# Rework of the final RMS-norm tail: hand-off from the last expert's combine matmuls, square sums, mean and weighting

A Trainium2 kernel in raw Bass, reviewed for correctness before it was run.

## The reference

~~~python
import jax, jax.numpy as jnp
from jax import lax
import numpy as np
D_MODEL = 1024
BATCH = 1
SEQ = 256
DEPTH = 1
GRID_W = 64
EPS = 1e-6
GLA_HEADS = 4
GLA_DK = 64
GLA_DV = 128
GLA_RANK = 16
GLA_NORMALIZER = 16.0
GLA_CHUNK = 64
ATT_HEADS = 8
ATT_KV_HEADS = 2
ATT_DH = 64
Q_BLOCK = 128
ROPE_THETA = 10000.0
N_EXPERTS = 32
TOP_K = 4
D_FF = D_MODEL
SWIGLU_ALPHA = 1.702
SWIGLU_LIMIT = 7.0
EXPERT_BLOCK = 256
GLA_QK = GLA_HEADS * GLA_DK
GLA_V = GLA_HEADS * GLA_DV
ATT_Q = ATT_HEADS * ATT_DH
ATT_KV = ATT_KV_HEADS * ATT_DH
D_MIX = GLA_V + ATT_Q
IN_SPLITS = (GLA_QK, GLA_QK, GLA_V, GLA_V, GLA_RANK, GLA_RANK, ATT_Q, ATT_KV, ATT_KV)
D_IN = GLA_QK * 2 + GLA_V * 2 + GLA_RANK * 2 + ATT_Q + ATT_KV * 2
kernel_name = "hybrid_gla_axialgqa_moe_encoder"
def rms_norm(x, g):
    xf = x.astype(jnp.float32)
    y = xf * lax.rsqrt(jnp.mean(xf * xf, axis=-1, keepdims=True) + EPS)
    return (y * g.astype(jnp.float32)).astype(x.dtype)
def split_cols(z, sizes):
    out, o = [], 0
    for s in sizes:
        out.append(z[..., o:o + s])
        o += s
    return out
def gla_chunked(q, k, v, g, strict):
    B, H, S, DK = q.shape
    DV = v.shape[-1]
    C = GLA_CHUNK
    N = S // C
    qf = q.astype(jnp.float32).reshape(B, H, N, C, DK)
    kf = k.astype(jnp.float32).reshape(B, H, N, C, DK)
    vf = v.astype(jnp.float32).reshape(B, H, N, C, DV)
    b = jnp.cumsum(g.astype(jnp.float32).reshape(B, H, N, C, DK), axis=3)
    b_last = b[:, :, :, C - 1:C]
    b_mid = b[:, :, :, C // 2 - 1:C // 2]
    scores = jnp.einsum('bhnid,bhnjd->bhnij', qf * jnp.exp(b - b_mid), kf * jnp.exp(b_mid - b))
    pos = jnp.arange(C)
    mask = (pos[:, None] > pos[None, :]) if strict else (pos[:, None] >= pos[None, :])
    scores = jnp.where(mask, scores, 0.0)
    o_intra = jnp.einsum('bhnij,bhnjv->bhniv', scores, vf)
    delta = jnp.einsum('bhncd,bhncv->bhndv', kf * jnp.exp(b_last - b), vf)
    decay = jnp.exp(b_last[:, :, :, 0])
    def step(state, inp):
        d, dl = inp
        return d[..., None] * state + dl, state
    s0 = jnp.zeros((B, H, DK, DV), jnp.float32)
    _, s_prev = lax.scan(step, s0, (jnp.moveaxis(decay, 2, 0), jnp.moveaxis(delta, 2, 0)))
    s_prev = jnp.moveaxis(s_prev, 0, 2)
    o_inter = jnp.einsum('bhncd,bhndv->bhncv', qf * jnp.exp(b), s_prev)
    return (o_intra + o_inter).reshape(B, H, S, DV)
def gla_group(q, k, v, r, zf, zb, w_gf, b_gf, w_gb, b_gb, head_g):
    B, S, _ = q.shape
    def heads(t, d):
        return t.reshape(B, S, GLA_HEADS, d).transpose(0, 2, 1, 3)
    g_fwd = jax.nn.log_sigmoid((zf @ w_gf + b_gf).astype(jnp.float32)) / GLA_NORMALIZER
    g_bwd = jax.nn.log_sigmoid((zb @ w_gb + b_gb).astype(jnp.float32)) / GLA_NORMALIZER
    qh = heads(q, GLA_DK) * (GLA_DK ** -0.5)
    kh = heads(k, GLA_DK)
    vh = heads(v, GLA_DV)
    o_f = gla_chunked(qh, kh, vh, heads(g_fwd, GLA_DK), strict=False)
    flip = lambda t: jnp.flip(t, axis=2)
    o_b = flip(gla_chunked(flip(qh), flip(kh), flip(vh), flip(heads(g_bwd, GLA_DK)), strict=True))
    o = rms_norm(o_f + o_b, head_g)
    o = o.transpose(0, 2, 1, 3).reshape(B, S, GLA_V)
    return (o * jax.nn.silu(r.astype(jnp.float32))).astype(q.dtype)
def rope_1d(x, pos):
    half = x.shape[-1] // 2
    inv = ROPE_THETA ** (-jnp.arange(half, dtype=jnp.float32) / half)
    ang = pos.astype(jnp.float32)[:, None] * inv[None, :]
    cos = jnp.cos(ang)[:, None, :]
    sin = jnp.sin(ang)[:, None, :]
    x1, x2 = x[..., :half], x[..., half:]
    return jnp.concatenate([x1 * cos - x2 * sin, x2 * cos + x1 * sin], axis=-1)
def axial_rope(x, row_pos, col_pos):
    h = x.shape[-1] // 2
    return jnp.concatenate([rope_1d(x[..., :h], row_pos), rope_1d(x[..., h:], col_pos)], axis=-1)
def gqa_group(q, k, v, q_g, k_g, row_pos, col_pos):
    B, S, _ = q.shape
    G = ATT_HEADS // ATT_KV_HEADS
    NB = S // Q_BLOCK
    qh = q.reshape(B, S, ATT_HEADS, ATT_DH)
    kh = k.reshape(B, S, ATT_KV_HEADS, ATT_DH)
    vh = v.reshape(B, S, ATT_KV_HEADS, ATT_DH)
    qf = axial_rope(rms_norm(qh, q_g).astype(jnp.float32), row_pos, col_pos) * (ATT_DH ** -0.5)
    kf = axial_rope(rms_norm(kh, k_g).astype(jnp.float32), row_pos, col_pos)
    qb = qf.reshape(B, NB, Q_BLOCK, ATT_KV_HEADS, G, ATT_DH).transpose(1, 0, 3, 4, 2, 5)
    kf = kf.transpose(0, 2, 1, 3)
    vf = vh.astype(jnp.float32).transpose(0, 2, 1, 3)
    def attend(q_blk):
        s = jnp.einsum('bkgqd,bksd->bkgqs', q_blk, kf)
        p = jax.nn.softmax(s, axis=-1)
        return jnp.einsum('bkgqs,bksd->bkgqd', p, vf)
    o = lax.map(attend, qb)
    o = o.transpose(1, 0, 4, 2, 3, 5).reshape(B, S, ATT_Q)
    return o.astype(q.dtype)
def moe_ffn(x, w_router, b_router, w1, b1, w2, b2):
    B, S, D = x.shape
    xt = x.reshape(-1, D)
    T = xt.shape[0]
    A = T * TOP_K
    logits = (xt @ w_router + b_router).astype(jnp.float32)
    top_val, top_idx = lax.top_k(logits, TOP_K)
    gates = jax.nn.softmax(top_val, axis=-1)
    flat_e = top_idx.reshape(-1)
    order = jnp.argsort(flat_e)
    sorted_e = flat_e[order]
    tok_sorted = order // TOP_K
    gate_sorted = gates.reshape(-1)[order]
    counts = jnp.bincount(flat_e, length=N_EXPERTS).astype(jnp.int32)
    padded = ((counts + EXPERT_BLOCK - 1) // EXPERT_BLOCK) * EXPERT_BLOCK
    starts_sorted = jnp.cumsum(counts) - counts
    pad_ends = jnp.cumsum(padded)
    starts_pad = pad_ends - padded
    dest = starts_pad[sorted_e] + (jnp.arange(A, dtype=jnp.int32) - starts_sorted[sorted_e])
    P = ((A + EXPERT_BLOCK - 1) // EXPERT_BLOCK) * EXPERT_BLOCK + N_EXPERTS * EXPERT_BLOCK
    n_blocks = P // EXPERT_BLOCK
    buf = jnp.zeros((P, D), xt.dtype).at[dest].set(xt[tok_sorted])
    block_start = jnp.arange(n_blocks, dtype=jnp.int32) * EXPERT_BLOCK
    block_expert = jnp.minimum(jnp.searchsorted(pad_ends, block_start, side='right'), N_EXPERTS - 1)
    def expert_block(args):
        xb, e = args
        h = (xb @ w1[e] + b1[e]).astype(jnp.float32)
        h_glu = jnp.minimum(h[:, :D_FF], SWIGLU_LIMIT)
        h_lin = jnp.clip(h[:, D_FF:], -SWIGLU_LIMIT, SWIGLU_LIMIT)
        act = (h_glu * jax.nn.sigmoid(SWIGLU_ALPHA * h_glu) * (h_lin + 1.0)).astype(xb.dtype)
        return act @ w2[e] + b2[e]
    yb = lax.map(expert_block, (buf.reshape(n_blocks, EXPERT_BLOCK, D), block_expert))
    y_assign = yb.reshape(P, D)[dest].astype(jnp.float32) * gate_sorted[:, None]
    y = jax.ops.segment_sum(y_assign, tok_sorted, num_segments=T)
    return y.reshape(B, S, D).astype(x.dtype)
def setup_inputs(seed: int = 0) -> dict:
    key = jax.random.key(seed)
    ks = jax.random.split(key, 20)
    f32 = jnp.float32
    L = DEPTH
    def nrm(k, shape, scale):
        return jax.random.normal(k, shape, f32) * scale
    def gain(k, shape):
        return 1.0 + 0.05 * jax.random.normal(k, shape, f32)
    return {
        "x": nrm(ks[0], (BATCH, SEQ, D_MODEL), 1.0),
        "mix_norm_g": gain(ks[1], (L, D_MODEL)),
        "w_in": nrm(ks[2], (L, D_MODEL, D_IN), D_MODEL ** -0.5),
        "w_gate_f": nrm(ks[3], (L, GLA_RANK, GLA_QK), GLA_RANK ** -0.5),
        "b_gate_f": nrm(ks[4], (L, GLA_QK), 0.1),
        "w_gate_b": nrm(ks[5], (L, GLA_RANK, GLA_QK), GLA_RANK ** -0.5),
        "b_gate_b": nrm(ks[6], (L, GLA_QK), 0.1),
        "gla_head_g": gain(ks[7], (L, GLA_DV)),
        "q_norm_g": gain(ks[8], (L, ATT_DH)),
        "k_norm_g": gain(ks[9], (L, ATT_DH)),
        "w_out": nrm(ks[10], (L, D_MIX, D_MODEL), D_MIX ** -0.5),
        "ffn_norm_g": gain(ks[11], (L, D_MODEL)),
        "w_router": nrm(ks[12], (L, D_MODEL, N_EXPERTS), D_MODEL ** -0.5),
        "b_router": nrm(ks[13], (L, N_EXPERTS), 0.01),
        "w1": nrm(ks[14], (L, N_EXPERTS, D_MODEL, 2 * D_FF), D_MODEL ** -0.5),
        "b1": nrm(ks[15], (L, N_EXPERTS, 2 * D_FF), 0.02),
        "w2": nrm(ks[16], (L, N_EXPERTS, D_FF, D_MODEL), D_FF ** -0.5),
        "b2": nrm(ks[17], (L, N_EXPERTS, D_MODEL), 0.02),
        "final_norm_g": gain(ks[18], (D_MODEL,)),
    }
def reference(x, mix_norm_g, w_in, w_gate_f, b_gate_f, w_gate_b, b_gate_b, gla_head_g,
              q_norm_g, k_norm_g, w_out, ffn_norm_g, w_router, b_router, w1, b1, w2, b2,
              final_norm_g):
    B, S, D = x.shape
    rows = S // GRID_W
    row_pos = jnp.repeat(jnp.arange(rows, dtype=jnp.int32), GRID_W)
    col_pos = jnp.tile(jnp.arange(GRID_W, dtype=jnp.int32), rows)
    h = x
    for l in range(DEPTH):
        n = rms_norm(h, mix_norm_g[l])
        z = n @ w_in[l]
        gq, gk, gv, gr, zf, zb, aq, ak, av = split_cols(z, IN_SPLITS)
        o_gla = gla_group(gq, gk, gv, gr, zf, zb, w_gate_f[l], b_gate_f[l],
                          w_gate_b[l], b_gate_b[l], gla_head_g[l])
        o_att = gqa_group(aq, ak, av, q_norm_g[l], k_norm_g[l], row_pos, col_pos)
        h = h + jnp.concatenate([o_gla, o_att], axis=-1) @ w_out[l]
        h = h + moe_ffn(rms_norm(h, ffn_norm_g[l]), w_router[l], b_router[l],
                        w1[l], b1[l], w2[l], b2[l])
    return rms_norm(h, final_norm_g)
_drawn_inputs = setup_inputs
def setup_inputs(seed=0):
    import zlib
    import numpy as np
    out = dict(_drawn_inputs(seed))
    spreads = {}
    factors = {'q_norm_g': 4.03, 'k_norm_g': 3.393, 'b1': 5.42, 'b2': 6.244}
    for name, (base, spread) in spreads.items():
        noise = np.random.default_rng([zlib.crc32(name.encode()), seed]).standard_normal(out[name].shape)
        drawn = base * np.exp(spread * noise) if base else spread * noise
        out[name] = __import__('jax').numpy.asarray(drawn.astype(out[name].dtype))
    for name, factor in factors.items():
        out[name] = (out[name] * factor).astype(out[name].dtype)
    return out
~~~

## The kernel before

This version passed the check below.

Parts that the change does not touch are left out, as marked.

~~~python
from contextlib import ExitStack
import numpy as np
import concourse.bass as bass
from concourse import mybir
F32 = mybir.dt.float32
I32 = mybir.dt.int32
U32 = mybir.dt.uint32
BF16 = mybir.dt.bfloat16
ALU = mybir.AluOpType
ACT = mybir.ActivationFunctionType
AX = mybir.AxisListType
P = 128
SEQ = 256
TILES = SEQ // P
D = 1024
KD = D // P
EPS = 1e-6
GRID_W = 64
GLA_HEADS, DK, DV, RANK, CHUNK = 4, 64, 128, 16, 64
GLA_NORMALIZER = 16.0
CHUNKS = SEQ // CHUNK
HEADS, KV_HEADS, DH = 8, 2, 64
ROPE_THETA = 10000.0
EXPERTS, TOP_K, FF = 32, 4, 1024
PARTS = 3
ALPHA, LIMIT = 1.702, 7.0
GLA_QK, GLA_V, ATT_Q, ATT_KV = GLA_HEADS * DK, GLA_HEADS * DV, HEADS * DH, KV_HEADS * DH
C_GQ = 0
C_GK = C_GQ + GLA_QK
C_GV = C_GK + GLA_QK
C_GR = C_GV + GLA_V
C_ZG = C_GR + GLA_V
C_AQ = C_ZG + 2 * RANK
C_AK = C_AQ + ATT_Q
C_AV = C_AK + ATT_KV
C_FIRST = C_GV
C_TAIL = C_AQ + 6 * DH
D_IN = C_AV + ATT_KV
CAP = 64
GROUPS = P // CAP
ROUNDS = SEQ // CAP
FG = FF // GROUPS
SUB = FG // P
SLOTS = 8
SLOT = 4096
B_ROWS = PARTS * EXPERTS
CONSTS = 3 + 4
LATE = 2
SENTINEL = 3e38
WORK = 14080
EARLY = (19, 31, 49)
OUTSIDE = len(EARLY)
TURN = 1
PAIRS_FROM = 72
SOON = (0, 1, 4)
FINE = (3, 4, 5)
# ... lines 57 to 60 left out
PER_EXPERT = W1_CHUNKS + W2_CHUNKS
UNROLL = 4
PER_BODY = UNROLL * PER_EXPERT
PAIR = 2
WRITTEN = 4
BIAS_AT, RESIDUAL_AT = 13, 15
# ... lines 67 to 70 left out
LOADS_PER_BODY = PER_BODY // SLOTS
TABLE = ROUNDS * EXPERTS + UNROLL
ATT_PAIRS = HEADS // KV_HEADS
def shape_constants():
    p = np.arange(P)
    ident = np.eye(P)
    slots = np.tile(np.arange(1, CAP + 1), (P, GROUPS))
# ... lines 78 to 83 left out
    keep = np.tile((np.arange(2 * SEQ) % CHUNK != 0) * 1.0, (P, 1))
# ... lines 85 to 96 left out
def encoder_layer(nc, x, w_in, w_out, w_router, w1, b1, w2, b2, gate_w, columns, rows, final_g,
                  c_keep, c_front, later, split, out):
    ctx = ExitStack()
    with ctx:
        def sb(name, shape, dt=F32):
            return ctx.enter_context(nc.sbuf_tensor(name, shape, dt))[tuple(slice(None) for _ in shape)]
        def sem(name):
            return ctx.enter_context(nc.semaphore(name))
# ... lines 105 to 147 left out
        QK = ATT_Q + ATT_KV
# ... lines 149 to 197 left out
        gatedT = back(TILES, P)
        xg = back(KD * CAP)
        res = back(D // GROUPS)
        assert back.at <= KD * SEQ
        back = Carve(work, at_split + SLOT // W1_ROWS)
        at_glu = back.at
        glu = back(FG)
        lin = back(FG)
        rows_sb = glu
        part_sb = back(TILES, P)
        gateT = part_sb.rearrange("p t c -> p (t c)")
        hidT = back(SUB, P)
        left = Carve(work, at_split)(TILES, D)
        assert back.at <= WORK
        b1_wide = tok.rearrange("p t d -> p (t d)")
        hT = [turned[:, :, 0:P], Carve(work, at_glu)(KD, P)]
        ffn_pairs = sb("ffn_pairs", [P, KD])
        bank = [ctx.enter_context(nc.psum_tensor(f"bank{i}", [P, 512], F32))[:, :] for i in range(8)]
        names = """xa0_in xa1_in xb_in win0_rest_in ident_done col_in const_in late_in w_out_att_in w_out_gla_in fin_g_in b1_in b2_in pairs_in stored
            sq_done var_done rstd_done xT_ps xT_v xT_a diag_done rms_ps rms_sb pass1 pass2 pass3
            zg_tok zgT_ps zg_sb gqk_sb raw_sb raw_sq hvar_done hrstd_done rope_done wr_done
            gates_ps gates_sb gabs gln arg_done exp_done gla_ready kk_done
            gv_sb gr_sb gr_sig swish_done sg_done qkT_ps qkT_sb
            score_ps nmax_done prob_done prob_normed probT_ps probT_a probT_v attT_ps attT_sb att_used
            backward_ps mix_ps mix_a mix_done ogla_ps ogla_sq ogla_var ogla_rstd ogla_sb
            glaT_ps glaT_v glaT_a h_ps h_done hsq var2 rstd2 hT_ps hT_v hT_a
            parts_ps part_sb_done logit_ps top_done wexp_done chosen_done rank_ps count_ps tables_done gateT_ps gateT_sb extra_done
            onehot_ready onehot_first half_gathered half_rows half_turned half_xg gathered rows_done turned_ps xg_ready glu_ready sig_ready hid_ready combined
            half_used gated_ready gatedT_ps gatedT_sb hidT_ps hidT_sb res_ready chunk_used
            y_gained ysq ysum var3 fin_a fin_v
            dve_step pool_step b1_split marks sel_ready""".split()
        S = type("Semaphores", (), {n: sem(n) for n in names})
        win_in = [sem(f"win_in{k}") for k in range(KD)]
        slot_in = [sem(f"slot_in{s}") for s in range(SLOTS)]
        pair_in = [sem(f"pair_in{s}") for s in range(SLOTS // PAIR)]
        piece_in = [sem(f"piece_in{i}") for i in range(GROUPS * len(FINE))]
        early_in = [sem(f"early_in{s}") for s in range(OUTSIDE)]
        Y = (0, 1, 3, 4)
        ATT_A, ATT_B = (1, 4), (0, 3)
        RAW_PARTS = 4
        PAIR_BANKS = ((0, 1), (3, 4))
        MIX = (2, 5)
        VALUES, BACKWARD = 6, 7
        PARTS_BANK = (6, 0)
        block = ctx.enter_context(nc.Block())
        ring_chunks = [c for c in range(WRITTEN * PER_BODY) if c not in EARLY]
        def slot_of(c):
            return (c - OUTSIDE + TURN) % SLOTS
        def ring_slot(c):
            return (ring_chunks.index(c) + TURN) % SLOTS
        def earlier_halves(i):
            return sum(1 for o in SOON if o + SLOTS <= i and (o + TURN) % SLOTS == (i + TURN) % SLOTS)
        def slot(s):
            return ring[:, s * SLOT:(s + 1) * SLOT]
        def halves(tile, i):
            n = W2_ROWS // GROUPS
            return tile.rearrange("p (m r) -> p m r", r=W2_ROWS)[:, :, i * n:(i + 1) * n]
# ... lines 255 to 257 left out
        def _(sp):
# ... lines 259 to 365 left out
            sp.wait_ge(S.chunk_used, last * PER_BODY + (final_first % PER_BODY + 1))
            sp.dma_start(fin_g, final_g.broadcast_to([P, D])).then_inc(S.fin_g_in, 16)
            for t in range(TILES):
                if t == 0:
                    sp.wait_ge(S.fin_a, 1)
                    sp.dma_start(out[0:P, 0:512], tok[:, 0, 0:512]).then_inc(S.stored, 16)
                sp.wait_ge(S.fin_v, t + 1)
                sp.dma_start(out[t * P:(t + 1) * P, 512:D], tok[:, t, 512:D]).then_inc(S.stored, 16)
            sp.wait_ge(S.stored, 16 * 2 * TILES)
        @block.gpsimd
# ... lines 376 to 408 left out
        def _(act):
# ... lines 410 to 413 left out
            for k in (2, 3, 6, 7):
# ... lines 415 to 419 left out
                nc.scalar.activation(turned[:, k, :], bank[7][:, (k % 2) * SEQ:(k % 2 + 1) * SEQ], ACT.Copy,
                                     scale=mix_g[:, k:k + 1]).then_inc(S.xT_a, 1)
            act.wait_ge(S.rms_ps, 1)
            nc.scalar.activation(rms, bank[6][:, 0:SEQ], ACT.Copy).then_inc(S.rms_sb, 1)
            act.wait_ge(S.rstd_done, TILES)
            def raw_out(t):
# ... lines 426 to 430 left out
                nc.scalar.activation(by_head[:, 0, :, :], a[:, 2 * RANK:2 * RANK + 4 * DH].rearrange("p (b d) -> p b d", d=DH),
                                     ACT.Copy, scale=inv).then_inc(S.raw_sb, 1)
                nc.scalar.activation(by_head[:, 1, 0:2, :], a[:, 2 * RANK + 4 * DH:2 * RANK + 6 * DH].rearrange("p (b d) -> p b d", d=DH),
                                     ACT.Copy, scale=inv).then_inc(S.raw_sb, 1)
                act.wait_ge(S.pass1, TILES + t + 1)
                nc.scalar.activation(by_head[:, 1, 2:4, :], b[:, 0:2 * DH].rearrange("p (b d) -> p b d", d=DH),
                                     ACT.Copy, scale=inv).then_inc(S.raw_sb, 1)
                nc.scalar.activation(raw[:, t, ATT_Q:QK], b[:, 2 * DH:2 * DH + ATT_KV], ACT.Copy, scale=inv).then_inc(S.raw_sb, 1)
            raw_out(0)
            raw_out(1)
            for t in range(TILES):
                nc.scalar.activation(av[:, t, :], bank[ATT_B[t]][:, 2 * DH + ATT_KV:2 * DH + 2 * ATT_KV], ACT.Copy,
                                     scale=stat[:, 4 + t:5 + t]).then_inc(S.raw_sb, 1)
            act.wait_ge(S.raw_sb, RAW_PARTS * TILES)
            nc.scalar.activation(sq, raw, ACT.Square).then_inc(S.raw_sq, 1)
            act.wait_ge(S.gates_sb, 4)
            nc.scalar.activation(gA, gM, ACT.Abs).then_inc(S.gabs, 1)
            act.wait_ge(S.gabs, 1)
            nc.scalar.activation(gA, gA, ACT.Exp, scale=-1.0).then_inc(S.gabs, 1)
            act.wait_ge(S.gabs, 2)
            nc.scalar.activation(gA, gA, ACT.Ln, bias=1.0).then_inc(S.gln, 1)
            act.wait_ge(S.arg_done, 1)
            nc.scalar.activation(gX, gA, ACT.Exp, scale=1.0 / GLA_NORMALIZER).then_inc(S.exp_done, 1)
            act.wait_ge(S.exp_done, 1)
            nc.scalar.activation(gA, gA, ACT.Exp, scale=-1.0 / GLA_NORMALIZER).then_inc(S.exp_done, 1)
            act.wait_ge(S.pass2, KD)
            act.wait_ge(S.hvar_done, 1)
            for t in range(TILES):
                nc.scalar.activation(gv[:, t, :], bank[6 + t][:, :], ACT.Copy, scale=stat[:, 4 + t:5 + t]).then_inc(S.gv_sb, 1)
            def gate_out():
                act.wait_ge(S.pass3, KD)
                for t in range(TILES):
                    nc.scalar.activation(sg[:, t, :], bank[MIX[t]][:, :], ACT.Copy, scale=stat[:, 4 + t:5 + t]).then_inc(S.gr_sb, 1)
            def attended(j):
                act.wait_ge(S.attT_ps, 2 * j + 2)
# ... lines 466 to 475 left out
            for i in range(ATT_PAIRS):
# ... lines 477 to 489 left out
                if i == 0:
                    act.wait_ge(S.arg_done, 2)
                    nc.scalar.activation(gB, gB, ACT.Exp, scale=1.0 / GLA_NORMALIZER).then_inc(S.exp_done, 1)
                    nc.scalar.activation(gM, gM, ACT.Exp, scale=1.0 / GLA_NORMALIZER).then_inc(S.exp_done, 1)
                if i == 2:
                    gate_out()
# ... lines 496 to 501 left out
            for t in range(TILES):
                nc.scalar.activation(tok[:, t, GLA_V:D], sg[:, t, :], ACT.Sigmoid).then_inc(S.gr_sig, 1)
            act.wait_ge(S.ogla_ps, 2)
            for t in range(TILES):
                nc.scalar.activation(tok[:, t, 0:GLA_V], bank[MIX[t]][:, :], ACT.Square).then_inc(S.ogla_sq, 1)
            act.wait_ge(S.glaT_ps, 2)
            nc.scalar.activation(turned[:, 0:4, P:SEQ], bank[7][:, :].rearrange("p (k t) -> p k t", t=P),
                                 ACT.Copy).then_inc(S.glaT_a, 1)
            def square(t, nb):
                act.wait_ge(S.h_done, 2 * t + nb + 1)
                if t > 0:
                    act.wait_ge(S.hsq, nb + 1)
                cols = slice(nb * 512, (nb + 1) * 512)
                nc.scalar.activation(bank[MIX[nb]][:, :], h[:, t, cols], ACT.Square,
                                     accum_out=stat[:, 8 + 2 * t + nb:9 + 2 * t + nb]).then_inc(S.hsq, 1)
            def turned_out(t, half, b):
                act.wait_ge(S.hT_ps, 2 * t + half + 1)
# ... lines 519 to 531 left out
            for t in range(TILES):
                act.wait_ge(S.top_done, t + 1)
                nc.scalar.activation(weight[:, t, :], logit[:, t, 0:EXPERTS], ACT.Exp, bias=stat[:, 6 + t:7 + t])\
                    .then_inc(S.wexp_done, 1)
            act.wait_ge(S.gathered, 1)
            nc.scalar.activation(rows_sb[:, SEQ:2 * SEQ], bank[6][:, 0:SEQ], ACT.Copy).then_inc(S.rows_done, 1)
            def rows_out(n):
                act.wait_ge(S.gathered, n + 1)
                act.wait_ge(S.hid_ready, n)
                nc.scalar.activation(rows_sb, bank[6][:, :], ACT.Copy).then_inc(S.rows_done, 1)
            def expert(n):
                act.wait_ge(S.glu_ready, n + 1)
                nc.scalar.activation(bank[2][:, :], glu, ACT.Sigmoid, scale=ALPHA).then_inc(S.sig_ready, 1)
                rows_out(n + 1)
                act.wait_ge(S.hidT_ps, n + 1)
# ... lines 547 to 550 left out
                    .then_inc(S.gatedT_sb, 1)
                act.wait_ge(S.chunk_used, (n + 1) * PER_EXPERT)
                nc.scalar.activation(res, bank[6][:, :], ACT.Copy).then_inc(S.res_ready, 1)
            for n in range(UNROLL):
                expert(n)
            bodies = EXPERTS // UNROLL
            act.wait_ge(S.extra_done, 1)
            rounds = act.value_load(extra[0:1, 0:1], min_val=0, max_val=ROUNDS - 1)
            with act.Fori(1, rounds * bodies + (bodies - 1)) as it:
                for q in range(UNROLL):
                    expert(it * UNROLL + q)
            final = rounds * EXPERTS + (EXPERTS - 1)
            for q in range(UNROLL - 1):
                expert(rounds * EXPERTS + (EXPERTS - UNROLL + q))
            for i in range(GROUPS):
                act.wait_ge(S.glu_ready, final + (i + 1))
                nc.scalar.activation(halves(bank[2][:, :], i), halves(glu, i), ACT.Sigmoid, scale=ALPHA).then_inc(S.sig_ready, 1)
                act.wait_ge(S.hidT_ps, final + (i + 1))
                nc.scalar.activation(hidT[:, 2 * i:2 * i + 2, :], bank[(6, 2)[i]][:, 0:SEQ].rearrange("p (r q) -> p r q", q=P), ACT.Copy)\
                    .then_inc(S.hidT_sb, 1)
            act.wait_ge(S.gatedT_ps, final + 1)
            nc.scalar.activation(gatedT, bank[7][:, 0:SEQ].rearrange("p (t q) -> p t q", q=P), ACT.Copy)\
                .then_inc(S.gatedT_sb, 1)
            act.wait_ge(S.chunk_used, (final + 1) * PER_EXPERT)
            nc.scalar.activation(res, bank[6][:, :], ACT.Copy).then_inc(S.res_ready, 1)
            def square_y(i):
                t, nb = divmod(i, 2)
                nc.scalar.activation(left[:, t, nb * 512:(nb + 1) * 512], bank[Y[i]][:, :], ACT.Square,
                                     accum_out=stat[:, 8 + i:9 + i]).then_inc(S.ysq, 1)
            act.wait_ge(S.combined, rounds * (TILES * EXPERTS) + (TILES * (EXPERTS - 1) + 1))
            square_y(0)
            square_y(1)
            act.wait_ge(S.combined, rounds * (TILES * EXPERTS) + (TILES * (EXPERTS - 1) + 2))
            square_y(2)
            square_y(3)
            for t in range(TILES):
                act.wait_ge(S.rstd2, TILES + t + 1)
                act.wait_ge(S.y_gained, t + 1)
                nc.scalar.activation(tok[:, t, 0:512], tok[:, t, 0:512], ACT.Copy, scale=stat[:, 4 + t:5 + t]).then_inc(S.fin_a, 1)
            act.wait_ge(S.fin_a, TILES)
            act.dma_start(out[P:SEQ, 0:512], tok[:, 1, 0:512]).then_inc(S.stored, 16)
        @block.vector
        def _(dve):
            steps = [0]
            def step(ins):
                steps[0] += 1
                ins.then_inc(S.dve_step, 1)
                dve.wait_ge(S.dve_step, steps[0])
            def mean_eps(out_, in_, n):
                return nc.vector.tensor_scalar(out_, in_, 1.0 / n, EPS, ALU.mult, ALU.add)
            dve.wait_ge(S.col_in, 16)
            def x_out(k):
                dve.wait_ge(S.xT_ps, k // 2 + 1)
                nc.vector.tensor_scalar(turned[:, k, :], bank[6][:, (k % 2) * SEQ:(k % 2 + 1) * SEQ], mix_g[:, k:k + 1], None,
                                        ALU.mult).then_inc(S.xT_v, 1)
            x_out(0)
            x_out(1)
            dve.wait_ge(S.xb_in, 16 * TILES)
            step(nc.vector.scalar_tensor_tensor(swp.rearrange("p a b -> p (a b)")[:, 0:D], h[:, 1, :], 1.0, h[:, 1, :],
                                                ALU.mult, ALU.mult, accum_out=stat[:, 1:2]))
            x_out(4)
            x_out(5)
            dve.wait_ge(S.sq_done, 1)
            for t in range(TILES):
                mean_eps(stat[:, 2 + t:3 + t], stat[:, t:t + 1], D).then_inc(S.var_done, 1)
            dve.wait_ge(S.rstd_done, TILES)
            dve.wait_ge(S.ident_done, 1)
# ... lines 618 to 647 left out
            NH = HEADS + KV_HEADS
# ... lines 649 to 677 left out
            step(nc.vector.tensor_reduce(stat[:, 28:48], sq.rearrange("p t (h d) -> p (t h) d", d=DH), AX.X, ALU.add))
            mean_eps(stat[:, 8:28], stat[:, 28:48], DH).then_inc(S.hvar_done, 1)
            dve.wait_ge(S.zgT_ps, 1)
            nc.vector.tensor_copy(zg, bank[2][:, 0:SEQ]).then_inc(S.zg_sb, 1)
# ... lines 682 to 685 left out
            for g in range(4):
                nc.vector.tensor_scalar(gM[:, g, :], bank[Y[g]][:, 0:SEQ], gate_b[:, g:g + 1], None, ALU.add).then_inc(S.gates_sb, 1)
            dve.wait_ge(S.dve_step, steps[0])
            step(nc.vector.tensor_tensor(rot, rot, swp, ALU.add))
# ... lines 690 to 808 left out
            for t in range(TILES):
                dve.wait_ge(S.gr_sig, t + 1)
                nc.vector.tensor_tensor(sg[:, t, :], sg[:, t, :], tok[:, t, GLA_V:D], ALU.mult).then_inc(S.swish_done, 1)
            dve.wait_ge(S.ogla_sq, TILES)
            g8 = tok[:, :, 0:GLA_V].rearrange("p t (h d) -> p t h d", d=DV)
            for t in range(TILES):
                last = nc.vector.tensor_reduce(stat[:, 56 + 4 * t:60 + 4 * t], g8[:, t, :, :], AX.X, ALU.add)
            step(last)
            mean_eps(stat[:, 48:56], stat[:, 56:64], DV).then_inc(S.ogla_var, 1)
            dve.wait_ge(S.ogla_rstd, 1)
            dve.wait_ge(S.sg_done, 1)
# ... lines 820 to 829 left out
            def bias_select(n):
                nc.vector.tensor_scalar(sel, slots[0:B_ROWS, 0:CAP], 0.0, pick[0:B_ROWS, bass.ds(n, 1)], ALU.mult, ALU.add)\
                    .then_inc(S.sel_ready, 1)
            def add_h(t, nb):
                dve.wait_ge(S.h_ps, 2 * t + nb + 1)
                cols = slice(nb * 512, (nb + 1) * 512)
                nc.vector.tensor_tensor(h[:, t, cols], bank[Y[2 * t + nb]][:, :], h[:, t, cols], ALU.add).then_inc(S.h_done, 1)
            def turned_out(t, half, b):
                dve.wait_ge(S.hT_ps, 2 * t + half + 1)
                nc.vector.tensor_copy(hT[t][:, half * 4:half * 4 + 4, :],
                                      bank[b][:, :].rearrange("p (k t) -> p k t", t=P)).then_inc(S.hT_v, 1)
            def mean_square(t):
                dve.wait_ge(S.hsq, 2 * t + 2)
                step(mean_eps(stat[:, t:t + 1], stat[:, 8 + 2 * t:9 + 2 * t], D))
                nc.vector.scalar_tensor_tensor(stat[:, 2 + t:3 + t], stat[:, 9 + 2 * t:10 + 2 * t], 1.0 / D, stat[:, t:t + 1],
                                               ALU.mult, ALU.add).then_inc(S.var2, 1)
            def choose(t):
                dve.wait_ge(S.logit_ps, t + 1)
# ... lines 848 to 868 left out
            def first_mask(t):
# ... lines 870 to 872 left out
                nc.vector.tensor_scalar(onehot[:, t, :], slots[:, 0:CAP], rank_t[:, t, 0:1], stat[:, 4 + t:5 + t],
                                        ALU.is_equal, ALU.mult)\
                    .then_inc((S.onehot_first, S.onehot_ready)[t], 1)
            def tables():
                dve.wait_ge(S.wexp_done, TILES)
# ... lines 878 to 900 left out
            def gather_mask(n):
                for t in range(TILES):
                    last = nc.vector.tensor_scalar(onehot[:, t, :], slots[:, 0:CAP], rank_t[:, t, bass.ds(n, 1)],
                                                   stat[:, 4 + t:5 + t], ALU.is_equal, ALU.mult)
                last.then_inc(S.onehot_ready, 1)
            def gathered_out(n):
                dve.wait_ge(S.turned_ps, n + 1)
                nc.vector.tensor_tensor(xg.rearrange("p (h r c) -> p h r c", h=GROUPS, c=CAP),
                                        bank[2][:, :].rearrange("p (r h c) -> p h r c", h=GROUPS, c=CAP),
                                        ffn_pairs.rearrange("p (h r o) -> p h r o", h=GROUPS, o=1).broadcast_to([P, GROUPS, W1_RUN, CAP]),
                                        ALU.mult).then_inc(S.xg_ready, 1)
            def half_rows_out():
                dve.wait_ge(S.half_gathered, 1)
                nc.vector.tensor_copy(rows_sb[:, 0:SEQ], bank[3][:, 0:SEQ]).then_inc(S.half_rows, 1)
            def half_out(half, b):
                n = KD // 2
                runs = W1_RUN // GROUPS
                dve.wait_ge((S.half_turned, S.turned_ps)[half], 1)
                nc.vector.tensor_tensor(xg[:, half * n * CAP:(half + 1) * n * CAP].rearrange("p (j r c) -> p j r c", j=GROUPS, c=CAP),
                                        bank[b][:, SEQ:2 * SEQ].rearrange("p (r j c) -> p j r c", j=GROUPS, c=CAP),
                                        ffn_pairs[:, half * n:(half + 1) * n].rearrange("p (j r o) -> p j r o", j=GROUPS, o=1)
                                        .broadcast_to([P, GROUPS, runs, CAP]), ALU.mult).then_inc((S.half_xg, S.xg_ready)[half], 1)
            def expert(n):
                dve.wait_ge(S.gatedT_ps, n)
# ... lines 925 to 927 left out
                last.then_inc(S.gated_ready, 1)
                dve.wait_ge(S.gathered, n + 1)
                gather_mask(n + 1)
                dve.wait_ge(S.chunk_used, n * PER_EXPERT + W1_CHUNKS)
                nc.vector.tensor_scalar(glu, bank[2][:, :], LIMIT, None, ALU.min).then_inc(S.glu_ready, 1)
                nc.vector.tensor_scalar(lin, bank[5][:, :], LIMIT, -LIMIT, ALU.min, ALU.max).then_inc(S.dve_step, 1)
                dve.wait_ge(S.dve_step, n * 2 + (base + 1))
                nc.vector.scalar_tensor_tensor(lin, lin, 1.0, glu, ALU.add, ALU.mult).then_inc(S.dve_step, 1)
                dve.wait_ge(S.dve_step, n * 2 + (base + 2))
                dve.wait_ge(S.sig_ready, n + 1)
                nc.vector.tensor_tensor(lin, lin, bank[2][:, :], ALU.mult).then_inc(S.hid_ready, 1)
                gathered_out(n + 1)
                bias_select(n + 1)
# ... lines 941 to 949 left out
            base = steps[0]
            for n in range(UNROLL):
                expert(n)
            bodies = EXPERTS // UNROLL
            dve.wait_ge(S.extra_done, 1)
            rounds = dve.value_load(extra[0:1, 0:1], min_val=0, max_val=ROUNDS - 1)
            with dve.Fori(1, rounds * bodies + (bodies - 1)) as it:
                for q in range(UNROLL):
                    expert(it * UNROLL + q)
            final = rounds * EXPERTS + (EXPERTS - 1)
            for q in range(UNROLL - 1):
                expert(rounds * EXPERTS + (EXPERTS - UNROLL + q))
            dve.wait_ge(S.gatedT_ps, final)
            for t in range(TILES):
                last = nc.vector.tensor_scalar(gated[:, t, :], slots, rank_t[:, t, bass.ds(final, 1)],
                                               gate_t[:, t, bass.ds(final, 1)], ALU.is_equal, ALU.mult)
            last.then_inc(S.gated_ready, 1)
            dve.wait_ge(S.chunk_used, final * PER_EXPERT + W1_CHUNKS)
            for i in range(GROUPS):
                lin_i = halves(lin, i)
                nc.vector.tensor_scalar(halves(glu, i), halves(bank[2][:, :], i), LIMIT, None, ALU.min).then_inc(S.glu_ready, 1)
                nc.vector.tensor_scalar(lin_i, halves(bank[5][:, :], i), LIMIT, -LIMIT, ALU.min, ALU.max).then_inc(S.dve_step, 1)
                dve.wait_ge(S.dve_step, final * 2 + (base + 2 * i + 1))
                nc.vector.scalar_tensor_tensor(lin_i, lin_i, 1.0, halves(glu, i), ALU.add, ALU.mult).then_inc(S.dve_step, 1)
                dve.wait_ge(S.dve_step, final * 2 + (base + 2 * i + 2))
                dve.wait_ge(S.sig_ready, final + (i + 1))
                nc.vector.tensor_tensor(lin_i, lin_i, halves(bank[2][:, :], i), ALU.mult).then_inc(S.hid_ready, 1)
            def gained(t, nb):
                cols = slice(nb * 512, (nb + 1) * 512)
                nc.vector.tensor_tensor(tok[:, t, cols], bank[Y[2 * t + nb]][:, :], fin_g[:, cols], ALU.mult).then_inc(S.y_gained, 1)
            def mean_y(t):
                nc.vector.tensor_tensor(stat[:, t:t + 1], stat[:, 8 + 2 * t:9 + 2 * t], stat[:, 9 + 2 * t:10 + 2 * t], ALU.add)\
                    .then_inc(S.ysum, 1)
                dve.wait_ge(S.ysum, t + 1)
                mean_eps(stat[:, 2 + t:3 + t], stat[:, t:t + 1], D).then_inc(S.var3, 1)
            def scaled(t):
                dve.wait_ge(S.rstd2, TILES + t + 1)
                nc.vector.scalar_tensor_tensor(tok[:, t, 512:D], bank[Y[2 * t + 1]][:, :], stat[:, 4 + t:5 + t], fin_g[:, 512:D],
                                               ALU.mult, ALU.mult).then_inc(S.fin_v, 1)
            dve.wait_ge(S.fin_g_in, 16)
            dve.wait_ge(S.combined, rounds * (TILES * EXPERTS) + (TILES * (EXPERTS - 1) + 1))
            dve.wait_ge(S.ysq, 1)
            gained(0, 0)
            dve.wait_ge(S.ysq, 2)
            mean_y(0)
            dve.wait_ge(S.ysq, 3)
            gained(1, 0)
            dve.wait_ge(S.ysq, 4)
            mean_y(1)
            scaled(0)
            scaled(1)
        @block.tensor
        def _(pe):
            mm = nc.tensor.matmul
            def warm(n):
                for _ in range(n):
                    mm(bank[0][:, 0:P], ones, ones, start=True, stop=True)
            pe.wait_ge(S.marks, 1)
            warm(7)
            pe.wait_ge(S.ident_done, 1)
            def turn_x(pair, t):
                for k in (2 * pair, 2 * pair + 1):
                    o = (k % 2) * SEQ + t * P
                    last = nc.tensor.transpose(bank[6 + pair % 2][:, o:o + P], h[:, t, k * P:(k + 1) * P], ident)
                if t == TILES - 1:
                    last.then_inc(S.xT_ps, 1)
            for t in range(TILES):
                pe.wait_ge((S.xa0_in, S.xa1_in)[t], 16)
                for pair in range(2):
                    turn_x(pair, t)
            warm(1)
            def turn_rest():
                pe.wait_ge(S.xb_in, 16 * TILES)
                for pair in range(2, KD // 2):
                    pe.wait_ge(S.xT_v if pair == 2 else S.xT_a, 2)
# ... lines 1025 to 1137 left out
            OFF_DIAGONAL = ((0, 0, 64, 1, 0, 0), (0, 0, 128, 2, 0, 1), (0, 0, 128, 3, 0, 5), (1, 0, 64, 3, 0, 4),
# ... lines 1139 to 1240 left out
            pe.wait_ge(S.w_out_gla_in, 16)
            def out_gla(t, nb, ks):
                for k in ks:
                    last = mm(bank[Y[2 * t + nb]][:, :], xT(k, t), w_out_gla[:, k, nb * 512:(nb + 1) * 512],
# ... lines 1245 to 1299 left out
            RUNS = W1_RUN // GROUPS
            def first_gather(half, t):
                if half == 0 and t == 0:
                    keep_busy(4)
                pe.wait_ge((S.onehot_first, S.onehot_ready)[t], 1)
                for j in range(GROUPS):
                    last = mm(bank[(3, 6)[half]][j * CAP:(j + 1) * CAP, 0:RUNS * P], onehot[:, t, :],
                              h[:, t, half * 512:(half + 1) * 512].rearrange("p (m r) -> p m r", r=W1_RUN)[:, :, j * RUNS:(j + 1) * RUNS], start=t == 0, stop=t == TILES - 1, skip_group_check=True)
                if t == 1:
                    last.then_inc((S.half_gathered, S.gathered)[half], 1)
            def turn_first(half):
                pe.wait_ge((S.half_rows, S.rows_done)[half], 1)
                apart = rows_sb[:, half * RUNS * P:(half + 1) * RUNS * P].rearrange("p (m r) -> p m r", r=RUNS)
                for r in range(RUNS):
                    last = nc.tensor.transpose(bank[(3, 6)[half]][:, (RUNS + r) * P:(RUNS + r + 1) * P], apart[:, :, r], ident)
                last.then_inc((S.half_turned, S.turned_ps)[half], 1)
            def gather(n):
                pe.wait_ge(S.onehot_ready, n + 1)
                pe.wait_ge(S.xg_ready, n)
                if not isinstance(n, int) or n >= 2:
                    pe.wait_ge(S.res_ready, n - 1)
                for t in range(TILES):
                    for j in range(GROUPS):
                        last = mm(bank[6][j * CAP:(j + 1) * CAP, :], onehot[:, t, :], h[:, t, j * 512:(j + 1) * 512],
                                  start=t == 0, stop=t == TILES - 1, skip_group_check=True)
                last.then_inc(S.gathered, 1)
            def turn_rows(n):
                pe.wait_ge(S.rows_done, n + 1)
                apart = rows_sb.rearrange("p (m r) -> p m r", r=W1_RUN)
                for r in range(W1_RUN):
                    last = nc.tensor.transpose(bank[2][:, r * P:(r + 1) * P], apart[:, :, r], ident)
                last.then_inc(S.turned_ps, 1)
            def add_h(i):
                t, nb = divmod(i, 2)
                mm(bank[Y[i]][:, :], ident, h[:, t, nb * 512:(nb + 1) * 512], start=False, stop=False, skip_group_check=True)
            def combine(i, start=False, stop=False):
                t, j = divmod(i, 2)
                last = mm(bank[Y[i]][:, :], gatedT[j * CAP:(j + 1) * CAP, t, :], res[j * CAP:(j + 1) * CAP, :],
                          start=start, stop=stop, skip_group_check=True)
                if j == 1:
                    last.then_inc(S.combined, 1)
            def nth_in_body(u):
                return u // SLOTS + 1
            def loaded(q, r, it, final_body):
                u = q * PER_EXPERT + r
                if isinstance(it, int):
                    c = it * PER_BODY + u
                    if c in EARLY:
                        i = EARLY.index(c)
                        pe.wait_ge(early_in[i], 16 if i < OUTSIDE - 1 else 16 * W1_ROWS)
                        return early[i] if i < OUTSIDE - 1 else early_rows
                    s = ring_slot(c)
                    if c < PAIRS_FROM:
                        pe.wait_ge(slot_in[s], (ring_chunks.index(c) // SLOTS + 1 + earlier_halves(ring_chunks.index(c))) * 16)
                    elif r % PAIR == 0:
                        pe.wait_ge(pair_in[s // PAIR], ((c - PAIRS_FROM) // SLOTS + 1) * 16)
                    return slot(s)
                s = slot_of(u)
                if final_body:
                    singles = (PAIRS_FROM - 1 - OUTSIDE - (s - TURN) % SLOTS) // SLOTS + 1
                    singles += sum(1 for o in SOON if (o + TURN) % SLOTS == s)
                    pe.wait_ge(slot_in[s], (singles + nth_in_body(u)) * 16)
                elif r % PAIR == 0:
                    pe.wait_ge(pair_in[s // PAIR], (it * LOADS_PER_BODY + (nth_in_body(u) - PAIRS_FROM // SLOTS)) * 16)
                return slot(s)
            def slot_for(q, r):
                return slot(slot_of(q * PER_EXPERT + r))
            def last_hidden(n, q):
                def turn(i):
                    pe.wait_ge(S.hid_ready, n + (i + 1))
                    apart = lin.rearrange("p (m r) -> p m r", r=W2_ROWS)
                    for r in range(2):
# ... lines 1372 to 1395 left out
            def expert(n, q, it, first=False, second=False, rows=None, final=False, final_body=False):
                if first:
                    pe.wait_ge(S.half_xg, 1)
                else:
                    start_hidden(n)
                    pe.wait_ge(S.xg_ready, n + 1)
                for c in range(W1_CHUNKS):
                    if first and c == W1_CHUNKS // 2:
                        pe.wait_ge(S.xg_ready, 1)
                    fine = final and c in FINE
                    chunk = slot_for(q, c) if fine else loaded(q, c, it, final_body)
# ... lines 1407 to 1432 left out
                if final:
                    last_hidden(n, q)
                    return
                pe.wait_ge(S.hid_ready, n + 1)
                apart = lin.rearrange("p (m r) -> p m r", r=W2_ROWS)
                for r in range(W2_ROWS):
# ... lines 1439 to 1474 left out
            for q in range(UNROLL):
                expert(rounds * EXPERTS + (EXPERTS - UNROLL + q), q, rounds * bodies + (bodies - 1),
                       final=q == UNROLL - 1, final_body=True)
            pe.wait_ge(S.res_ready, rounds * EXPERTS + EXPERTS)
            for i in range(4):
                combine(i, stop=True)
def kernel(x, mix_norm_g, w_in, w_gate_f, b_gate_f, w_gate_b, b_gate_b, gla_head_g, q_norm_g, k_norm_g,
# ... lines 1482 to 1513 left out
    for name, a in arrays.items():
        a = np.ascontiguousarray(a)
        feeds[f"in_{name}_dram"] = a
        aps[name] = nc.dram_tensor(f"in_{name}_dram", a.shape, mybir.dt.from_np(a.dtype), kind="ExternalInput").ap()
    aps["out"] = nc.dram_tensor("out_dram", (SEQ, D), F32, kind="ExternalOutput").ap()
# ... lines 1519 to 1522 left out
~~~

## The change

The change shortens the end of the kernel, from the last expert's combine to the final norm. Each final accumulator bank is signalled by its own increment, so ScalarE can square a bank as soon as that bank is complete instead of waiting for a pair. The 1/D factor moves into the Square activation as a scale of D**-0.5. The two partial means and EPS are then added in one VectorE instruction, which removes a dependent step and its semaphore.

~~~diff
--- before.py
+++ after.py
@@ -23,8 +23,9 @@
 ROPE_THETA = 10000.0
 EXPERTS, TOP_K, FF = 32, 4, 1024
 PARTS = 3
 ALPHA, LIMIT = 1.702, 7.0
+ROOT_SHARE = D ** -0.5
 GLA_QK, GLA_V, ATT_Q, ATT_KV = GLA_HEADS * DK, GLA_HEADS * DV, HEADS * DH, KV_HEADS * DH
 C_GQ = 0
 C_GK = C_GQ + GLA_QK
 C_GV = C_GK + GLA_QK
@@ -221,11 +222,11 @@
             score_ps nmax_done prob_done prob_normed probT_ps probT_a probT_v attT_ps attT_sb att_used
             backward_ps mix_ps mix_a mix_done ogla_ps ogla_sq ogla_var ogla_rstd ogla_sb
             glaT_ps glaT_v glaT_a h_ps h_done hsq var2 rstd2 hT_ps hT_v hT_a
             parts_ps part_sb_done logit_ps top_done wexp_done chosen_done rank_ps count_ps tables_done gateT_ps gateT_sb extra_done
-            onehot_ready onehot_first half_gathered half_rows half_turned half_xg gathered rows_done turned_ps xg_ready glu_ready sig_ready hid_ready combined
+            onehot_ready onehot_first half_gathered half_rows half_turned half_xg gathered rows_done turned_ps xg_ready glu_ready sig_ready hid_ready
             half_used gated_ready gatedT_ps gatedT_sb hidT_ps hidT_sb res_ready chunk_used
-            y_gained ysq ysum var3 fin_a fin_v
+            y_gained ysq var3 fin_a fin_v tail_ps
             dve_step pool_step b1_split marks sel_ready""".split()
         S = type("Semaphores", (), {n: sem(n) for n in names})
         win_in = [sem(f"win_in{k}") for k in range(KD)]
         slot_in = [sem(f"slot_in{s}") for s in range(SLOTS)]
@@ -574,16 +575,13 @@
             act.wait_ge(S.chunk_used, (final + 1) * PER_EXPERT)
             nc.scalar.activation(res, bank[6][:, :], ACT.Copy).then_inc(S.res_ready, 1)
             def square_y(i):
                 t, nb = divmod(i, 2)
-                nc.scalar.activation(left[:, t, nb * 512:(nb + 1) * 512], bank[Y[i]][:, :], ACT.Square,
+                act.wait_ge(S.tail_ps, i + 1)
+                nc.scalar.activation(left[:, t, nb * 512:(nb + 1) * 512], bank[Y[i]][:, :], ACT.Square, scale=ROOT_SHARE,
                                      accum_out=stat[:, 8 + i:9 + i]).then_inc(S.ysq, 1)
-            act.wait_ge(S.combined, rounds * (TILES * EXPERTS) + (TILES * (EXPERTS - 1) + 1))
-            square_y(0)
-            square_y(1)
-            act.wait_ge(S.combined, rounds * (TILES * EXPERTS) + (TILES * (EXPERTS - 1) + 2))
-            square_y(2)
-            square_y(3)
+            for i in range(4):
+                square_y(i)
             for t in range(TILES):
                 act.wait_ge(S.rstd2, TILES + t + 1)
                 act.wait_ge(S.y_gained, t + 1)
                 nc.scalar.activation(tok[:, t, 0:512], tok[:, t, 0:512], ACT.Copy, scale=stat[:, 4 + t:5 + t]).then_inc(S.fin_a, 1)
@@ -973,29 +971,23 @@
                 nc.vector.scalar_tensor_tensor(lin_i, lin_i, 1.0, halves(glu, i), ALU.add, ALU.mult).then_inc(S.dve_step, 1)
                 dve.wait_ge(S.dve_step, final * 2 + (base + 2 * i + 2))
                 dve.wait_ge(S.sig_ready, final + (i + 1))
                 nc.vector.tensor_tensor(lin_i, lin_i, halves(bank[2][:, :], i), ALU.mult).then_inc(S.hid_ready, 1)
-            def gained(t, nb):
-                cols = slice(nb * 512, (nb + 1) * 512)
-                nc.vector.tensor_tensor(tok[:, t, cols], bank[Y[2 * t + nb]][:, :], fin_g[:, cols], ALU.mult).then_inc(S.y_gained, 1)
+            dve.wait_ge(S.fin_g_in, 16)
+            def weighted(t):
+                dve.wait_ge(S.ysq, 2 * t + 1)
+                nc.vector.tensor_tensor(tok[:, t, 0:512], bank[Y[2 * t]][:, :], fin_g[:, 0:512], ALU.mult).then_inc(S.y_gained, 1)
             def mean_y(t):
-                nc.vector.tensor_tensor(stat[:, t:t + 1], stat[:, 8 + 2 * t:9 + 2 * t], stat[:, 9 + 2 * t:10 + 2 * t], ALU.add)\
-                    .then_inc(S.ysum, 1)
-                dve.wait_ge(S.ysum, t + 1)
-                mean_eps(stat[:, 2 + t:3 + t], stat[:, t:t + 1], D).then_inc(S.var3, 1)
+                dve.wait_ge(S.ysq, 2 * t + 2)
+                nc.vector.tensor_scalar(stat[:, 2 + t:3 + t], stat[:, 8 + 2 * t:9 + 2 * t], stat[:, 9 + 2 * t:10 + 2 * t], EPS,
+                                        ALU.add, ALU.add).then_inc(S.var3, 1)
             def scaled(t):
                 dve.wait_ge(S.rstd2, TILES + t + 1)
                 nc.vector.scalar_tensor_tensor(tok[:, t, 512:D], bank[Y[2 * t + 1]][:, :], stat[:, 4 + t:5 + t], fin_g[:, 512:D],
                                                ALU.mult, ALU.mult).then_inc(S.fin_v, 1)
-            dve.wait_ge(S.fin_g_in, 16)
-            dve.wait_ge(S.combined, rounds * (TILES * EXPERTS) + (TILES * (EXPERTS - 1) + 1))
-            dve.wait_ge(S.ysq, 1)
-            gained(0, 0)
-            dve.wait_ge(S.ysq, 2)
+            weighted(0)
             mean_y(0)
-            dve.wait_ge(S.ysq, 3)
-            gained(1, 0)
-            dve.wait_ge(S.ysq, 4)
+            weighted(1)
             mean_y(1)
             scaled(0)
             scaled(1)
         @block.tensor
@@ -1335,10 +1327,10 @@
             def combine(i, start=False, stop=False):
                 t, j = divmod(i, 2)
                 last = mm(bank[Y[i]][:, :], gatedT[j * CAP:(j + 1) * CAP, t, :], res[j * CAP:(j + 1) * CAP, :],
                           start=start, stop=stop, skip_group_check=True)
-                if j == 1:
-                    last.then_inc(S.combined, 1)
+                if stop:
+                    last.then_inc(S.tail_ps, 1)
             def nth_in_body(u):
                 return u // SLOTS + 1
             def loaded(q, r, it, final_body):
                 u = q * PER_EXPERT + r
~~~

## The check

The check is the build for the chip, then a run in the instruction-level simulator with its race detector on. The run must end, and the outputs must be finite and agree with the reference within bounds. The ways it can end:

A. it passes
B. a data race: two accesses to the same memory (SBUF, PSUM or DRAM) that nothing orders, a PSUM bank conflict among them
C. a semaphore race: a wait that different increments can meet, or an increment or clear that is not ordered with a wait and can change what the wait sees
D. deadlock or hang: instructions wait on each other for ever, whether the build finds the cycle, the simulator stops, or the run times out
E. NaN or inf turns up in an output or on the way
F. wrong values: finite, but they differ from the reference by more than the check allows
G. a read of memory that was never written or still holds another tile's data, or an access out of bounds
H. the build refuses the kernel: no space, an operand or instruction that the hardware rules do not allow, or a check of the builder such as low-precision accumulation
I. the chip stops the program with an error

## The review, before the run

**Completion of the accumulators.** `combine` now increments `S.tail_ps` only under `if stop:`. The only visible caller with `stop=True` is the closing `for i in range(4): combine(i, stop=True)`, and the default is `stop=False`. That gives exactly four increments, in PE program order, outside the Fori loop.

Each `combine(i)` is one matmul that covers all of `bank[Y[i]]`. `res` stacks columns 0:512 on partitions 0–63 and 512:1024 on partitions 64–127, so `j` picks the column half. Bank `Y[i]` is therefore final once `tail_ps` reaches i+1. `square_y(i)` waits for exactly that, and the largest wait is 4 of 4.

**PSUM banks.** `Y = (0, 1, 3, 4)` gives distinct banks. While ScalarE squares bank 0, PE may write bank 1, 3 or 4, so they do not meet.

- `weighted(0)` reads bank 0 after `ysq >= 1`, when ScalarE has left it. `weighted(1)` reads bank 3 after `ysq >= 3`.
- `scaled(0)` reads bank 1 after `rstd2 >= 3`. That follows `var3 >= 1`, which DVE issued after `ysq >= 2`.
- `scaled(1)` reads bank 4 after `rstd2 >= 4`, hence after `ysq >= 4`.

DVE no longer waits on PE directly. Its order is PE to ScalarE by `tail_ps`, then ScalarE to DVE by `ysq`. The old code already depended on such a chain: `gained(1, 0)` read bank 3 with only ScalarE having waited for the second `combined` count.

**The `stat` columns.** ScalarE writes `stat[:, 8 + i]` through `accum_out`. `mean_y(t)` waits for `ysq >= 2t + 2` and reads columns 8+2t and 9+2t, both complete by then. It writes `stat[:, 2 + t]`, the same column that `mean_eps` wrote before, and still gives one `var3` increment per tile. The consumer of `var3` sees the same column and count. The removed `ysum` wait protected a VectorE read-after-write through `stat[:, t]`, and that intermediate no longer exists.

**`tok`, `left`, `fin_g`.** `weighted` writes `tok[:, t, 0:512]` and increments `y_gained` twice in all, matching the ScalarE waits `t + 1`. The `fin_g_in` wait still precedes every use of `fin_g`.

ScalarE may now write `left` after combine 0 rather than after combine 1. The remaining combines read `gatedT` and `res`. `left` starts at `at_split`, while glu, lin and their neighbours start at `at_split + SLOT // W1_ROWS`. With two rows per W1 chunk that is 2048 columns, exactly the size of `left`. Earlier PE readers of that space precede combine 0 in PE order.

**Loop and dropped increments.** `combined` was incremented twice per expert, but the only visible waits on it were the tail waits that are now gone. Reuse of `gatedT` and `res` inside the loop is guarded by `gatedT_ps` and `chunk_used`, which are unchanged.

**Deadlock.** ScalarE completes four squares before it waits on `rstd2`, and its squares need only PE. DVE reaches `mean_y(0)` with two of the squares done. No cycle appears.

**Numerics.** `D ** -0.5` is 0.03125, a power of two, so squaring the scaled value gives x²/1024 apart from the function's own rounding. The sum of two half-row totals is the mean, and EPS is added once. No second division by D remains: the new `mean_y` does not call `mean_eps`.

**Operand rules.** `tensor_scalar` takes a `[P, 1]` pointer scalar and an immediate. The kernel already mixes these kinds in `bias_select`, though in the other order. All operands are fp32 and start at partition 0. `Square` with an immediate scale resembles the existing `Sigmoid, scale=ALPHA`.

**Least trusted place.** The removal of `combined` and `ysum` from `names` deserves the least trust. A use left in an elided line would raise an attribute error at build. Nothing visible calls for one, because neither name has a purpose outside the accumulators and this tail.

Chances: A 93%, B 2%, C 1%, D 1%, E 0.5%, F 1%, G 0.5%, H 1%, I 0%.

Forecast: A.

## The result

The version passed the check. It also gave the right result on a Trainium2 chip.

## An earlier try

An earlier version of this change failed with a data race:

~~~text
PsumBankConflict: PSUM bank conflict (core 0): Activation READ(bank6) and the earlier DVE READ(bank6) both use PSUM bank 6, partitions 0-31, and nothing orders them: the earlier instruction is DVE instruction #509 and engine Activation is only synchronized with DVE instructions through #508. Two engines may not access one 2048-byte PSUM bank within the same 32-partition quadrant at the same time, reads included and whether or not their bytes overlap (here partitions 0-127 on DVE and 0-127 on Activation): the bank is one single-ported RAM per partition and the hardware does not arbitrate. On trn2 the NEFF runs to completion and NRT reports TRAINIUM_NC_ERROR_TYPE_PSUM_COLLISION (NRT_EXEC_COMPLETED_WITH_ERR, code 1004), a colliding read can return corrupted data and a colliding Activation or DVE write is mostly dropped; measured for every pairing of a PE write, an Activation read or write and a DVE read or write in one block, clean across quadrants and across banks. Order the two with a semaphore wait, or put them on different banks. (neuron-cc's scheduler fences such pairs, in a pass concourse does not run; Tile serializes the accesses to each PSUM bank.)
[cut]
~~~

From that version to this one:

~~~diff
--- before.py
+++ after.py
@@ -567,19 +567,19 @@
                 act.wait_ge(S.glu_ready, final + (i + 1))
                 nc.scalar.activation(halves(bank[2][:, :], i), halves(glu, i), ACT.Sigmoid, scale=ALPHA).then_inc(S.sig_ready, 1)
                 act.wait_ge(S.hidT_ps, final + (i + 1))
                 nc.scalar.activation(hidT[:, 2 * i:2 * i + 2, :], bank[(6, 2)[i]][:, 0:SEQ].rearrange("p (r q) -> p r q", q=P), ACT.Copy)\
                     .then_inc(S.hidT_sb, 1)
             act.wait_ge(S.gatedT_ps, final + 1)
             nc.scalar.activation(gatedT, bank[7][:, 0:SEQ].rearrange("p (t q) -> p t q", q=P), ACT.Copy)\
                 .then_inc(S.gatedT_sb, 1)
             act.wait_ge(S.chunk_used, (final + 1) * PER_EXPERT)
-            nc.scalar.activation(res[:, 0:256], bank[6][:, 0:256], ACT.Copy).then_inc(S.res_ready, 1)
+            nc.scalar.activation(res, bank[6][:, :], ACT.Copy).then_inc(S.res_ready, 1)
             def square_y(i):
                 t, nb = divmod(i, 2)
                 act.wait_ge(S.tail_ps, i + 1)
                 nc.scalar.activation(left[:, t, nb * 512:(nb + 1) * 512], bank[Y[i]][:, :], ACT.Square, scale=ROOT_SHARE,
                                      accum_out=stat[:, 8 + i:9 + i]).then_inc(S.ysq, 1)
             for i in range(4):
                 square_y(i)
             for t in range(TILES):
                 act.wait_ge(S.rstd2, TILES + t + 1)
@@ -967,34 +967,32 @@
                 lin_i = halves(lin, i)
                 nc.vector.tensor_scalar(halves(glu, i), halves(bank[2][:, :], i), LIMIT, None, ALU.min).then_inc(S.glu_ready, 1)
                 nc.vector.tensor_scalar(lin_i, halves(bank[5][:, :], i), LIMIT, -LIMIT, ALU.min, ALU.max).then_inc(S.dve_step, 1)
                 dve.wait_ge(S.dve_step, final * 2 + (base + 2 * i + 1))
                 nc.vector.scalar_tensor_tensor(lin_i, lin_i, 1.0, halves(glu, i), ALU.add, ALU.mult).then_inc(S.dve_step, 1)
                 dve.wait_ge(S.dve_step, final * 2 + (base + 2 * i + 2))
                 dve.wait_ge(S.sig_ready, final + (i + 1))
                 nc.vector.tensor_tensor(lin_i, lin_i, halves(bank[2][:, :], i), ALU.mult).then_inc(S.hid_ready, 1)
             dve.wait_ge(S.fin_g_in, 16)
-            dve.wait_ge(S.chunk_used, (final + 1) * PER_EXPERT)
-            nc.vector.tensor_copy(res[:, 256:512], bank[6][:, 256:512]).then_inc(S.res_ready, 1)
             def weighted(t):
-                dve.wait_ge(S.tail_ps, 2 * t + 1)
+                dve.wait_ge(S.ysq, 2 * t + 1)
                 nc.vector.tensor_tensor(tok[:, t, 0:512], bank[Y[2 * t]][:, :], fin_g[:, 0:512], ALU.mult).then_inc(S.y_gained, 1)
             def mean_y(t):
                 dve.wait_ge(S.ysq, 2 * t + 2)
                 nc.vector.tensor_scalar(stat[:, 2 + t:3 + t], stat[:, 8 + 2 * t:9 + 2 * t], stat[:, 9 + 2 * t:10 + 2 * t], EPS,
                                         ALU.add, ALU.add).then_inc(S.var3, 1)
             def scaled(t):
                 dve.wait_ge(S.rstd2, TILES + t + 1)
                 nc.vector.scalar_tensor_tensor(tok[:, t, 512:D], bank[Y[2 * t + 1]][:, :], stat[:, 4 + t:5 + t], fin_g[:, 512:D],
                                                ALU.mult, ALU.mult).then_inc(S.fin_v, 1)
             weighted(0)
+            mean_y(0)
             weighted(1)
-            mean_y(0)
             mean_y(1)
             scaled(0)
             scaled(1)
         @block.tensor
         def _(pe):
             mm = nc.tensor.matmul
             def warm(n):
                 for _ in range(n):
                     mm(bank[0][:, 0:P], ones, ones, start=True, stop=True)
@@ -1463,19 +1461,19 @@
             bodies = EXPERTS // UNROLL
             pe.wait_ge(S.extra_done, 1)
             rounds = pe.value_load(extra[0:1, 0:1], min_val=0, max_val=ROUNDS - 1)
             with pe.Fori(WRITTEN, rounds * bodies + (bodies - 1)) as it:
                 for q in range(UNROLL):
                     expert(it * UNROLL + q, q, it)
             for q in range(UNROLL):
                 expert(rounds * EXPERTS + (EXPERTS - UNROLL + q), q, rounds * bodies + (bodies - 1),
                        final=q == UNROLL - 1, final_body=True)
-            pe.wait_ge(S.res_ready, rounds * EXPERTS + EXPERTS + 1)
+            pe.wait_ge(S.res_ready, rounds * EXPERTS + EXPERTS)
             for i in range(4):
                 combine(i, stop=True)
 def kernel(x, mix_norm_g, w_in, w_gate_f, b_gate_f, w_gate_b, b_gate_b, gla_head_g, q_norm_g, k_norm_g,
            w_out, ffn_norm_g, w_router, b_router, w1, b1, w2, b2, final_norm_g):
     import concourse.bacc as bacc
     from concourse.bass_utils import run_bass_kernel_spmd
     def by_partition(v):
         return np.asarray(v).reshape(-1, P).T
     gate_w = np.zeros((2 * RANK, 2 * GLA_QK), np.float32)
~~~

## Why

The riskiest point is two engines in one PSUM bank, and the earlier try decides it. There ScalarE copied `res[:, 0:256]` from bank 6 while VectorE copied `res[:, 256:512]` from the same bank. Both were released by `chunk_used`, and neither waited for the other. The checker reported "Activation READ(bank6) and the earlier DVE READ(bank6) both use PSUM bank 6, partitions 0-31, and nothing orders them". Disjoint columns and two reads did not help. In the passing version ScalarE alone evacuates the bank with `nc.scalar.activation(res, bank[6][:, :], ACT.Copy)`. The PE's wait on `res_ready` returned to one increment for this step.

The same hazard exists on the accumulators, which ScalarE squares and VectorE weights. The order on each bank in `Y = (0, 1, 3, 4)` is a chain:
- PE to ScalarE: `act.wait_ge(S.tail_ps, i + 1)`.
- ScalarE to VectorE on banks 0 and 3: `dve.wait_ge(S.ysq, 2 * t + 1)`.
- ScalarE to VectorE on banks 1 and 4: `dve.wait_ge(S.rstd2, TILES + t + 1)`. By then VectorE has itself passed the wait for `ysq` at 2t + 2 in `mean_y(t)`.

The earlier try had `weighted` wait on `tail_ps` at 2t + 1. That is the same count that releases ScalarE's square of that bank, so both engines could read bank 0 or bank 3 together. The printed report names only bank 6. A version with that slip alone was not run.

The counts close. `combine` increments under `if stop:`, and the closing `for i in range(4): combine(i, stop=True)` supplies 1, 2, 3, 4 in PE order, against waits for 1, 2, 3, 4. The matmul that carries increment i+1 is the last one into `bank[Y[i]]`. Had the condition stayed `if j == 1`, every earlier expert's combines would have raised `tail_ps` too, as they raised `combined`, so the waits for 1 to 4 would have been met before the closing combines ran (not run). The tail waits also no longer contain `rounds`, because nothing inside the loop increments `tail_ps`.

The statistics hold because `mean_y(t)` waits for `ysq` at 2t + 2, when columns 8+2t and 9+2t of `stat` are both written. A wait for 2t + 1 would leave the second column unordered (not run). The old two-step form needed `ysum` between a VectorE write and a VectorE read. The new single instruction reads only what ScalarE wrote.

The numbers are unchanged in meaning. `ROOT_SHARE` is 1/32 exactly, so the squares carry the factor 1/1024. The sum of the two columns is then the mean, and EPS is added once. Leaving `mean_eps` in place would have divided by D twice (not run).

ScalarE's early write of `left` is safe if it meets no live reader. `left` takes 2048 columns from `at_split`, and the next carve begins at `at_split + SLOT // W1_ROWS`. That is 2048 columns on only if `W1_ROWS` is 2, which SLOT = 4096 and a W1 row of 2 × 1024 columns suggest.

The evidence does not settle how much time the change saves, whether other inputs with other values of `rounds` were run, or whether each slip above would be the first fault reported.

## On a chip

This version also gave the right result on a Trainium2 chip, so the pass does not rest on the simulator alone. The Trainium skill's page "PSUM — Partial Sum Buffer" says that colliding engines on one bank and quadrant are not arbitrated and that reads can return wrong data. The semaphore chain in the code therefore carries the safety; no repeat counts or timings on the chip are shown.

## The review in hindsight

The forecast was right. The step that decided it was to go bank by bank and name, for each VectorE read, the wait that follows ScalarE's square: "`weighted(0)` reads bank 0 after `ysq >= 1`, when ScalarE has left it." That is the ordering in which the passing version differs from the earlier try on those banks. The review also counted four `tail_ps` increments against a largest wait of 4, and checked that the 1/D factor is applied once.

Several steps rest on lines that are left out, among them that `rstd2` follows `var3`, and that no other line uses `combined` or `ysum`. The second was marked as the least trusted place. The first was stated as a fact, but VectorE's own `ysq` waits in `mean_y` already order its reads of banks 1 and 4 after ScalarE's squares, so the bank ordering did not hang on it.

## What to carry to other kernels

When the evacuation of one PSUM bank and quadrant is split between ScalarE and VectorE, look for a wait between the two engines even if they read disjoint columns. The checker refused two reads of one bank, and the Trainium skill's "PSUM — Partial Sum Buffer" page says the hardware does not arbitrate them. When two engines consume the same finished accumulator, let the second wait on the first consumer's semaphore; the producer's semaphore releases both at once. When the condition on an increment changes, recount the increments from every caller against each wait, for waits met too early as well as waits never met.
